# A change to a kernel

A Trainium2 kernel in raw Bass. Each change is traced through the code before it is run; then its result is given, and at the end why.

## The inputs

From the reference program:

~~~python
D_MODEL = 1024
BATCH = 1
SEQ = 512
DEPTH = 2
N_MIXERS = 2
CONV_CH = D_MODEL
CONV_KERNEL = 31
GMLP_CHUNK = 128
GMLP_GROUPS = 8
GMLP_DFF = 2 * D_MODEL
GMLP_HALF = GMLP_DFF // 2
GMLP_GROUP_CH = GMLP_HALF // GMLP_GROUPS
FFN_HIDDEN = 2816
FFN_CONV = 3
DEEPNORM_ALPHA = (2.0 * DEPTH) ** 0.25
DEEPNORM_BETA = (8.0 * DEPTH) ** -0.25
LN_EPS = 1e-5
N_CONV_LAYERS = (DEPTH + 1) // 2
N_GMLP_LAYERS = DEPTH // 2
kernel_name = "hybrid_conformer_gmlp_deepnorm"
_drawn_inputs = setup_inputs
def setup_inputs(seed: int = 0) -> dict:
    key = jax.random.key(seed)
    ks = iter(jax.random.split(key, 32))
    def nrm(shape, std):
        return jax.random.normal(next(ks), shape, jnp.float32) * std
    def xavier_out(shape):
        fan_in, fan_out = shape[-2], shape[-1]
        return nrm(shape, DEEPNORM_BETA * (2.0 / (fan_in + fan_out)) ** 0.5)
    na, nb, d = N_CONV_LAYERS, N_GMLP_LAYERS, D_MODEL
    inp = {}
    inp["x"] = nrm((BATCH, SEQ, d), 1.0)
    inp["conv_w_in"] = nrm((na, d, 2 * CONV_CH), d ** -0.5)
    inp["conv_b_in"] = nrm((na, 2 * CONV_CH), 0.02)
    inp["conv_w_dw"] = nrm((na, CONV_KERNEL, CONV_CH), CONV_KERNEL ** -0.5)
    inp["conv_b_dw"] = nrm((na, CONV_CH), 0.02)
    inp["conv_ln_g"] = 1.0 + nrm((na, CONV_CH), 0.05)
    inp["conv_ln_b"] = nrm((na, CONV_CH), 0.02)
    inp["conv_w_out"] = xavier_out((na, CONV_CH, d))
    inp["conv_b_out"] = nrm((na, d), 0.02)
    inp["gmlp_w_in"] = nrm((nb, d, GMLP_DFF), d ** -0.5)
    inp["gmlp_b_in"] = nrm((nb, GMLP_DFF), 0.02)
    inp["gmlp_ln_g"] = 1.0 + nrm((nb, GMLP_HALF), 0.05)
    inp["gmlp_ln_b"] = nrm((nb, GMLP_HALF), 0.02)
    inp["gmlp_w_s"] = nrm((nb, GMLP_GROUPS, GMLP_CHUNK, GMLP_CHUNK), 0.5 * GMLP_CHUNK ** -0.5)
    inp["gmlp_b_s"] = 1.0 + nrm((nb, GMLP_GROUPS, GMLP_CHUNK), 0.1)
    inp["gmlp_w_out"] = xavier_out((nb, GMLP_HALF, d))
    inp["gmlp_b_out"] = nrm((nb, d), 0.02)
    inp["ffn_w_up"] = nrm((DEPTH, d, 2 * FFN_HIDDEN), d ** -0.5)
    inp["ffn_b_up"] = nrm((DEPTH, 2 * FFN_HIDDEN), 0.02)
    inp["ffn_w_dw"] = nrm((DEPTH, FFN_CONV, 2 * FFN_HIDDEN), FFN_CONV ** -0.5)
    inp["ffn_b_dw"] = nrm((DEPTH, 2 * FFN_HIDDEN), 0.02)
    inp["ffn_w_down"] = xavier_out((DEPTH, FFN_HIDDEN, d))
    inp["ffn_b_down"] = nrm((DEPTH, d), 0.02)
    inp["norm1_g"] = 1.0 + nrm((DEPTH, d), 0.05)
    inp["norm1_b"] = nrm((DEPTH, d), 0.02)
    inp["norm2_g"] = 1.0 + nrm((DEPTH, d), 0.05)
    inp["norm2_b"] = nrm((DEPTH, d), 0.02)
    return inp
def setup_inputs(seed=0):
    import zlib
    import numpy as np
    out = dict(_drawn_inputs(seed))
    spreads = {}
    factors = {'conv_b_in': 8.0,
     'conv_b_dw': 6.127,
     'conv_ln_g': 4.127,
     'conv_ln_b': 8.0,
     'conv_b_out': 4.019,
     'gmlp_b_in': 8.0,
     'gmlp_ln_g': 8.0,
     'gmlp_ln_b': 42.643,
     'gmlp_b_out': 4.05,
     'ffn_b_up': 5.427,
     'ffn_b_dw': 5.555,
     'ffn_b_down': 2.798,
     'gmlp_b_s': 2.877}
    for name, (base, spread) in spreads.items():
        noise = np.random.default_rng([zlib.crc32(name.encode()), seed]).standard_normal(out[name].shape)
        drawn = base * np.exp(spread * noise) if base else spread * noise
        out[name] = __import__('jax').numpy.asarray(drawn.astype(out[name].dtype))
    for name, factor in factors.items():
        out[name] = (out[name] * factor).astype(out[name].dtype)
    return out
~~~

## The kernel

This version passes the check below. Parts that the changes do not touch are left out, as marked.

~~~python
import concourse.bass as bass
from concourse import mybir
P = 128
D = 1024
SEQ = 512
DEPTH = 2
NT = SEQ // P
KD = D // P
HID = 2816
KH = HID // P
KQ = KH // 2
HALF = 512
# ... lines 13 to 19 left out
UNIT = 1024
# ... lines 21 to 38 left out
LEAD = 3
FIRST = 2
SLICE = 2
# ... lines 42 to 63 left out
BY_DMA = range(LEAD + 2, U_CONV_OUT + 2)
LO_DMAS = [[LEAD + 2], [LEAD + 3], [LEAD + 4]] + [[u, u + 1] for u in range(LEAD + 5, U_CONV_OUT, 2)] + [[U_CONV_OUT], [U_CONV_OUT + 1]]
LO_DMA = {u: d for d in LO_DMAS for u in d}
HCOLS = SEQ // 2
HALVES = [slice(0, HCOLS), slice(HCOLS, SEQ)]
# ... lines 69 to 72 left out
HQ = SEQ // 2
S_FROM, S_TO = 2, 10
NS = S_TO - S_FROM
T_SLOTS = (0, 1, 3, 6)
S_ROWS, TF_ROWS, TH_ROWS = slice(0, 2), slice(2, 6), slice(6, 10)
CHUNKS = (slice(0, S_TO // 2), slice(S_TO // 2, S_TO))
# ... lines 79 to 98 left out
def build_trunk(nc, x_tm_d, x_fm_d, weights_d, params_d, rows_d, spatial_d, out_d):
# ... lines 100 to 129 left out
    xh = place("xh", [P, KD, SEQ], f32r)
    xl = place("xl", [P, KD, SEQ], f32r)
# ... lines 132 to 149 left out
    made = place("made", [P, 8, KQ, HQ], f32, h0)
    parts = place("parts", [P, 8, KQ, HQ], f32r, h0)
    def slot_of(tile, i):
        return tile[:, i, :, :]
    a11, a21, a12, a22 = [slot_of(made, i) for i in (2, 4, 5, 7)]
    a11h, a11l, a12h, a12l = [slot_of(parts, i) for i in (1, 0, 6, 3)]
    n5, n5h, n5l = slot_of(made, 4), slot_of(parts, 1), slot_of(parts, 4)
    s2, s2h, s2l = slot_of(made, 2), slot_of(parts, 6), slot_of(parts, 3)
    s4, s4h, s4l = slot_of(made, 5), slot_of(parts, 0), slot_of(parts, 5)
    v7, v7h, v7l = slot_of(made, 2), slot_of(parts, 1), slot_of(parts, 2)
    a22h, a22l = slot_of(parts, 6), slot_of(parts, 7)
    sum4h, sum4l, v2h, v2l = [parts[:, i, S_ROWS, :].rearrange("p k n -> p (k n)") for i in T_SLOTS]
# ... lines 162 to 168 stand in the diff
    p165 = [place(f"p165_{t}", [P, HALF], f32, h0 + o) for t, o in enumerate((33792, 35840))]
    at[0] = h0 + 8 * quarter
    assert at[0] <= nc.sbuf_usable_end, (at[0], nc.sbuf_usable_end)
    hend = at[0]
    at[0] = h0
    CW = PAD + SEQ
    xraw = place("xraw", [P, KD, SEQ], f32)
    glu = place("glu", [P, 2, CW], f32)
    gluh = place("gluh", [P, 2, CW], f32r)
    glul = place("glul", [P, 2, CW], f32r)
    sig = place("sig", [P, SEQ], f32)
# ... lines 180 to 197 left out
    bh = place("bh", [P, UNIT], f32r, h0 + T_SLOTS[0] * slot_size + row2)
    bl = place("bl", [P, UNIT], f32r, h0 + T_SLOTS[1] * slot_size + row2)
    scaled_up = place("scaled_up", [P, D], f32, h0 + T_SLOTS[2] * slot_size + row2)
    squares_up = place("squares_up", [P, D], f32, h0 + T_SLOTS[3] * slot_size + row2)
# ... lines 202 to 215 left out
    ps = nc.alloc_psum_tensor("ps", [P, 8, 512], f32)
    sem = nc.alloc_semaphore
# ... lines 218 to 235 left out
    x_hi = sem("x_hi")
    x_lo = sem("x_lo")
# ... lines 238 to 272 left out
    g_in = sem("g_in")
    v_in = sem("v_in")
    tap = sem("tap")
    LATER = FTAPS - 1
    PAD_TAPS = 2 * 2 * LATER
    tapb_ok = sem("tapb_ok")
    t_sum = sem("t_sum")
    t_hi = sem("t_hi")
    t_lo = sem("t_lo")
    s_sum = sem("s_sum")
    s_hi = sem("s_hi")
    s_lo = sem("s_lo")
# ... lines 285 to 292 stand in the diff
    h_lo = sem("h_lo")
    w_copied = [sem(f"w_copied{i}") for i in range(KQ)]
    w_sum = [sem(f"w_sum{j}") for j in range(AHEAD)]
    a_sum = sem("a_sum")
    s4_sum = sem("s4_sum")
    v7_sum = sem("v7_sum")
    a_hi = sem("a_hi")
    a_lo = sem("a_lo")
    p3_end = sem("p3_end")
    u_ok = sem("u_ok")
    q_ok = sem("q_ok")
    q_add = sem("q_add")
# ... lines 305 to 325 left out
    XC = X0 + 2 * KD
    XN = [XC + 2 * NT * (n + 1) for n in range(3)]
# ... lines 328 to 336 left out
    B0 = [0, 0, 4, 4]
    B1 = [4, 4, 0, 0]
    def split_at(u):
# ... lines 340 to 345 left out
        if u >= LATE:
            k = slice(2 * (u - LATE), 2 * (u - LATE) + 2)
            return xh[:, k, :].rearrange("p k n -> p (k n)"), xl[:, k, :].rearrange("p k n -> p (k n)")
# ... lines 349 to 378 left out
    def strassen_pair(u):
        for layer in range(DEPTH):
            i, c = divmod(u - U_UP[layer], 4)
            if S_FROM <= i < S_TO and c >= 2:
                return layer * NS + i - S_FROM, c
# ... lines 384 to 386 left out
    def quarter_of(x, k, t):
        return x[:, 4 * k:4 * k + 4, t * HQ:(t + 1) * HQ]
    def group(g):
        return slice(g * GROUP, min((g + 1) * GROUP, KQ))
    def products_at(n):
        return B0[n], B0[n] + 2, B1[n], B1[n] + 2, B0[n], B0[n] + 2, B1[n] + 2
# ... lines 393 to 403 left out
        for layer in range(DEPTH):
# ... lines 405 to 414 left out
    def _(eng):
# ... lines 416 to 423 left out
        for k in range(KD):
            if k % SLICE == 0:
                cols = slice(k * P, (k + SLICE) * P)
                eng.dma_start(raw[:, 0:FIRST, cols], weights_d[0:FIRST, :, cols].rearrange("o p n -> p o n")
# ... lines 428 to 462 left out
    def _(eng):
# ... lines 464 to 477 left out
        eng.affine_select(out=ident[:, :], in_=ident[:, :], compare_op=ALU.not_equal, fill=1.0, base=0,
                          pattern=[[-1, P]], channel_multiplier=1).then_inc(const_ok, 1)
# ... lines 480 to 490 left out
        def add_last(h, first, last):
            j = KD - 1
            for i in range(first, last):
# ... lines 494 to 498 left out
        def diagonals(j, first, last):
            n = last - first
            c = j * TAPS + PE_FROM[j] + first
            for dst, src, o in ((diagh, par, C_CDW_W), (diagl, dwl, 0)):
                w = src[:, o + c:o + c + n].rearrange("p (n o) -> p n o", o=1).broadcast_to([P, n, P])
                ins = eng.affine_select(out=dst[:, first:last, :], in_=w, compare_op=ALU.is_equal, fill=0.0,
# ... lines 505 to 509 left out
        eng.affine_select(out=diagf[1][:, 0:n, :], in_=w, compare_op=ALU.is_equal, fill=0.0,
                          base=0, pattern=[[0, n], [-1, P]], channel_multiplier=1).then_inc(diag_p, 1)
# ... lines 512 to 517 left out
        lo(LEAD + 2)
        add_products(0, range(4, 6))
        lo(LEAD + 3)
# ... lines 521 to 523 left out
        for j in range(1, KD):
            if j < KD - 1:
                lo(2 * j + LEAD + 1 if j > 1 else LEAD + 4)
# ... lines 527 to 542 left out
        first, second = slice(0, HALF), slice(HALF, UNIT)
# ... lines 544 to 548 left out
        def summed_weights(layer):
# ... lines 550 to 561 left out
            for step in range(5 * KQ):
# ... lines 563 to 567 left out
                if phase == 0:
                    eng.wait_ge(w_copied[i], 16 * 3 * (layer + 1))
                    issue(i, to[i, :, first], w2[i, :, first], ALU.add)
                    issue(i, to[KQ + i, :, second], w2[i, :, second], ALU.add)
                elif phase == 1:
                    issue(i, to[i, :, second], to[i, :, first])
# ... lines 574 to 581 left out
        def fourth_sum(to, i):
            return to[2 * KQ + i // 2, :, second if i % 2 else first]
        def up_sums(layer):
            eng.wait_ge(x_lo, XN[2 * layer])
# ... lines 586 to 592 left out
        eng.affine_select(out=wsraw[:, :, :], in_=wsraw[:, :, :], compare_op=ALU.is_ge, fill=0.0,
                          base=0, pattern=[[0, GROUPS], [1, P]], channel_multiplier=-1).then_inc(ws_m, 1)
# ... lines 595 to 604 left out
        eng.tensor_scalar(veps[:, t:t + 1], sqs[:, t:t + 1], 1.0 / D, eps_gap, ALU.mult, ALU.subtract).then_inc(eps_ok, 1)
        root(k, t, 1)
    @block.scalar
    def _(eng):
        def his(units):
            for u in units:
                if u < UNITS:
                    wait_split(eng, u)
                    eng.wait_ge(raw_in[u % RAW], loads_of(u % RAW) + u // RAW * 16)
                    eng.activation(split_at(u)[0], raw[:, u % RAW, :], ACT.Copy).then_inc(w_hi, 1)
                    if u in BY_DMA:
                        eng.activation(split_at(u)[1], raw[:, u % RAW, :], ACT.Copy, scale=-1.0).then_inc(w_neg, 1)
# ... lines 617 to 625 left out
        for k in range(KD):
            if k % SLICE == 0:
                s = k // SLICE
                eng.wait_ge(first_in[s], 16)
                ins = eng.activation(slice_of(wh, s), slice_of(raw, s), ACT.Copy)
                ins.then_inc(first_hi, 1) if k + SLICE < KD else ins.then_inc(w_hi, FIRST)
            eng.wait_ge(xfm_in[k], 16)
            eng.activation(xh[:, k, :], xraw[:, k, :], ACT.Copy).then_inc(x_hi, 1)
        his(range(FIRST, LEAD + 1))
        eng.wait_ge(par_in, 16)
        eng.wait_ge(const_ok, 3)
        def diagonals(j, taps):
            for q in taps:
                c = j * TAPS + PE_FROM[j] + q
                w = par[:, C_CDW_W + c:C_CDW_W + c + 1]
                if j < KD - 1:
                    if j > 2 and q < PE_TAPS[j - 2]:
                        eng.wait_ge(dw_pe, j - 2)
                    last = eng.activation(diagf[j % 2][:, q, :], ident[:, :], ACT.Copy, scale=w)
                else:
                    eng.wait_ge(dw_ok, 2)
                    eng.activation(diagh[:, q, :], ident[:, :], ACT.Copy, scale=w)
                    last = eng.activation(diagl[:, q, :], ident[:, :], ACT.Copy, scale=dwl[:, c:c + 1])
                diag_left[j] -= 1
                if diag_left[j] == 0:
                    last.then_inc(diag, 1)
        def begun(j, k, bank):
# ... lines 653 to 655 left out
            eng.activation(ps[:, bank, :], glu[:, j % 2, k:k + SEQ], ACT.Copy, scale=par[:, c:c + 1]).then_inc(own_ok, 1)
        def products(j, first, last):
            for i in range(first, last):
# ... lines 659 to 669 left out
                eng.activation(dst, glu[:, j % 2, k:k + SEQ], ACT.Copy, scale=par[:, c:c + 1]).then_inc(gp_prod, 1)
        def last_products(h, first, last):
            j = KD - 1
            for i in range(first, last):
# ... lines 674 to 687 left out
                eng.activation(dst, glu[:, j % 2, k:k + HCOLS], ACT.Copy, scale=par[:, c:c + 1]).then_inc(gp_prod, 1)
        def ct_out(j):
            eng.wait_ge(ct_pe, j + 1)
            eng.activation(ctm[:, :, j * P:(j + 1) * P],
                           ps[:, CT, :].rearrange("p (t n) -> p t n", t=NT), ACT.Copy).then_inc(ct_ok, 1)
        def last_ct_out(h):
            eng.wait_ge(ct_stat, h + 1)
            eng.activation(ctm[:, h * HT:(h + 1) * HT, D - P:D],
                           ps[:, CT, HALVES[h]].rearrange("p (t n) -> p t n", t=HT), ACT.Copy).then_inc(ct_ok, 1)
# ... lines 697 to 710 left out
        his([LEAD + 1, LEAD + 2])
        products(0, 4, 5)
        his([LEAD + 3])
# ... lines 714 to 716 left out
        his([LEAD + 4])
        for j in range(1, CHAINED):
# ... lines 719 to 724 left out
            if j == 2:
                eng.wait_ge(bo1_in, 16)
                eng.activation(brow[:, :], brow[:, :], ACT.Copy, scale=1.0 / ALPHA).then_inc(bo1_ok, 1)
# ... lines 728 to 733 left out
            his([2 * j + LEAD + 3])
            products(j, GP_TAPS[j] - 1, GP_TAPS[j])
            if j + 1 < CHAINED:
                his([2 * j + LEAD + 4])
# ... lines 738 to 752 left out
        eng.activation(gluh[:, 1, PAD:CW], glu[:, 1, PAD:CW], ACT.Copy).then_inc(glu_hi, 1)
# ... lines 754 to 757 left out
        his([U_CONV_OUT + 1])
        ct_out(KD - 2)
        last_products(1, 4, LAST_GP[1])
        his([U_CONV_OUT + 2])
        last_ct_out(0)
        ahead = {3: U_CONV_OUT + 3, 11: U_CONV_OUT + 4, 13: U_CONV_OUT + 5, 15: U_CONV_OUT + 6}
        for i in range(2 * KD):
            h, k = divmod(i, KD)
            eng.wait_ge(zt, i + 1)
            if i >= 2:
                eng.wait_ge(x_lo, X0 + i - 1)
# ... lines 769 to 771 left out
            eng.activation(xh[:, k, HALVES[h]], slb[:, i % 2, HALVES[h]], ACT.Copy).then_inc(x_hi, 1)
            if i == 6:
                last_ct_out(1)
            if i in ahead:
                his([ahead[i]])
        his(range(U_CONV_OUT + 7, U_UP0 + 2))
        eng.wait_ge(res0_ok, 16 * NT)
        row(brow[:, :], R_BO2, bo_in)
        def squared(n, t):
            eng.wait_ge(mean_ok, n * NT + t + 1)
            eng.activation(squares_at[n][:, :], res[:, t, :], ACT.Square, bias=negm[:, t:t + 1],
                           accum_out=sqs[:, t:t + 1]).then_inc(sq_ok, 1)
        def block_hi(n, t, q):
# ... lines 785 to 790 stand in the diff
                    block_hi(n, t - 1, 0)
                squared(n, t)
# ... lines 793 to 798 stand in the diff
                block_hi(n, NT - 1, 0)
                block_hi(n, NT - 1, 1)
        def ffn_up(layer, u0, bank0):
            first_tap = PAD_TAPS * (layer + 1) + 2 * LATER * KH * layer
            slot0 = IN_RING.index(u0 + RING) % RING
            if layer == 0:
                eng.wait_ge(tapb_ok, 2)
            other = 4 - bank0
            x_bank, y_bank = ps[:, bank0 + 3, 0:HQ], ps[:, bank0 + 2, 0:HQ]
            z_second = ps[:, other + 1, 0:HQ]
            two, three = [(slot0 + c) % RING for c in (2, 3)]
            raw2, raw3 = [(u0 + c) % RAW for c in (2, 3)]
            m0 = layer * NS - S_FROM
            pads = ((gpad, g_in), (vpad, v_in))
            in_banks = (ps[:, other + 2, :], ps[:, other + 3, :])
            in_sbuf = (gacc[:, :], vacc[:, :])
            def ahead(i, c):
                slot, part = (slot0 + c + LEAD) % RING, (u0 + c + LEAD) % RAW
                eng.wait_ge(w_used, i * 4 + (u0 + c + LEAD - RING + 1))
                eng.wait_ge(raw_in[part], i * 16 + loads_of(part) + 16 * ((u0 + c + LEAD) // RAW))
                eng.activation(wh[:, slot, :], raw[:, part, :], ACT.Copy).then_inc(w_hi, 1)
# ... lines 820 to 839 left out
            def high(i, q):
                eng.wait_ge(pr, i * 2 + (q + layer * KH + 1))
                h, f = ((a11h, a11), (a12h, a12))[q]
                eng.activation(h[:, bass.ds(i, 1), :], f[:, bass.ds(i, 1), :], ACT.Copy).then_inc(h_hi, 1)
            def regular(i, split, accs, last=False):
                for q in range(2):
                    split(2 * q)
                    started(i, q, 0, accs)
                    split(2 * q + 1)
                    started(i, q, 1, accs)
                    gate(i, q, accs)
                if last:
                    for q in range(2):
                        high(i, q)
            def kept(v, t, bank):
                eng.activation(held[v][t], bank, ACT.Copy).then_inc(snap, 1)
            def second(i):
                eng.wait_ge(raw_in[raw3], i * 16 + loads_of(raw3) + 16 * ((u0 + 3) // RAW))
                eng.activation(v2h, raw[:, raw3, HALF:UNIT], ACT.Copy).then_inc(w_hi, 1)
            def token_parts(js):
                for j in js:
                    eng.wait_ge(t_sum, T_SUMS * layer + T_ENDS[j])
                    eng.activation(t_h[j], t_f[j], ACT.Copy).then_inc(t_hi, 1)
            def strassen(i, more, between=None):
                eng.wait_ge(w_used, i * 4 + u0)
                eng.wait_ge(s_sum, i * 4 + (4 * m0 + 2))
                eng.activation(wh[:, three, :], raw[:, raw3, :], ACT.Copy).then_inc(s_hi, 1)
                eng.wait_ge(s_sum, i * 4 + (4 * m0 + 3))
                eng.activation(sum2h[:, :], raw[:, raw2, 0:HALF], ACT.Copy).then_inc(s_hi, 1)
                eng.wait_ge(s_sum, i * 4 + (4 * m0 + 4))
                eng.activation(sum4h, raw[:, raw2, HALF:UNIT], ACT.Copy).then_inc(s_hi, 1)
                started(i, 0, 0, in_banks)
                if between:
                    between()
                ahead(i, 1)
                started(i, 0, 1, in_banks)
                eng.wait_ge(st_pe, i * 5 + (5 * m0 + 1))
                kept(0, 0, x_bank)
                gate(i, 0, in_banks)
                ahead(i, 2)
                eng.wait_ge(st_pe, i * 5 + (5 * m0 + 2))
                kept(1, 1, y_bank)
                eng.wait_ge(st_pe, i * 5 + (5 * m0 + 3))
                kept(0, 1, x_bank)
                ahead(i, 3)
                eng.wait_ge(st_pe, i * 5 + (5 * m0 + 4))
                kept(1, 0, z_second)
                if more:
                    second(i + 1)
                products_read(i, 1)
                for v, (buf, signal) in enumerate(pads):
                    eng.wait_ge(st_rd, i * 4 + (4 * m0 + 2 * v + 2))
                    eng.activation(in_banks[v], buf[:, FPAD:], ACT.Identity, scale=par[:, bass.ds(newest_at(i, 1, v), 1)],
                                   bias=par[:, bass.ds(column(i, 1, v) + C_FDW_B, 1)]).then_inc(signal, 1)
                gate(i, 1, in_banks)
            def first_strassen(c):
                ahead(S_FROM - 1, c)
                if c == 0:
                    eng.wait_ge(bo_in, 16 * (2 * layer + 1))
# ... lines 899 to 905 stand in the diff
                    eng.wait_ge(pr, 2 * S_TO + layer * KH)
                if c in (1, 3):
# ... lines 908 to 916 stand in the diff
            regular(KQ - 1, highs, in_sbuf, True)
        def ffn_down(layer, n, u0, rows):
            def hi_of(to, of, g):
                eng.activation(to[:, group(g), :], of[:, group(g), :], ACT.Copy).then_inc(a_hi, 1)
            for i in range(3 * KQ):
                his([u0 + LEAD + i])
                if i == ROWS_AT:
                    rows()
                if i == KQ:
                    eng.wait_ge(c_rd, READS * layer + R_P1 + 2)
                    eng.activation(p16[:, :, :], ps[:, B0[n]:B0[n] + 2, :], ACT.Copy).then_inc(u_ok, 1)
# ... lines 928 to 945 left out
            if n == 3:
                eng.wait_ge(norm_in, 32 * 4)
                eng.wait_ge(q_ok, 4 * DEPTH)
                eng.activation(ps[:, GROW_BANK:GROW_BANK + 2, :], grow[:, :].rearrange("p (b n) -> p b n", b=2),
                               ACT.Copy).then_inc(grow_ok, 1)
            his([u0 + 3 * KQ + 3])
            if n == 3:
                his([u0 + 3 * KQ + 4, u0 + 3 * KQ + 5])
            squared(n, 0)
            if n < 3:
                his([u0 + 3 * KQ + 4])
            eng.wait_ge(sq_ok, n * NT + 1)
            squared(n, 1)
            if n < 3:
                his([u0 + 3 * KQ + 5])
                his([U_GV, U_GV + 1])
                block_hi(n, 0, 0)
                block_hi(n, 0, 1)
                his([U_GV + 2, U_GV + 3])
# ... lines 965 to 999 left out
        for h in range(2):
            for t in range(NT):
                eng.wait_ge(v_ev, h * NT + t + 1)
                eng.activation(vtm[:, t, h * HALF:(h + 1) * HALF], vtm[:, t, h * HALF:(h + 1) * HALF], ACT.Gelu).then_inc(v_gelu, 1)
                if h == 0:
                    his([U_GV + 4 + t])
            if h == 0:
                row(glb[:, :], R_GLB, gm_in)
                his(range(U_GU, U_GU + LEAD))
        his([U_GU + LEAD])
        eng.wait_ge(ws_m, 1)
        eng.activation(wsp[:, :, 0, :], wsraw[:, :, :], ACT.Copy).then_inc(ws_hi, 1)
# ... lines 1012 to 1014 left out
        for j in range(KD - 1):
            gelu_u(j)
            his([U_GU + 4 + j])
            if j < NT:
                eng.wait_ge(v_n, j + 1)
                eng.activation(vh[:, j, :], vtm[:, j, :], ACT.Copy).then_inc(v_hi, 1)
        eng.wait_ge(res_ok, NT)
        row(brow[:, :], R_BO4, bo_in)
        for g in range(GROUPS):
# ... lines 1024 to 1026 left out
            eng.activation(xh[:, g, :], uu[:, g, :], ACT.Copy).then_inc(us_hi, 1)
            if g == 0:
                gelu_u(KD - 1)
            if g == 1:
                his([U_GOUT + 3])
            if g % 2 and g >= 3:
                his([U_GOUT + 4 + (g - 3) // 2])
        his(range(U_GOUT + 7, U_UP1 + 2))
# ... lines 1035 to 1038 left out
    def _(eng):
        def los(units):
            for u in units:
                if u < UNITS:
# ... lines 1043 to 1045 left out
                    eng.tensor_tensor(l, raw[:, u % RAW, :], h.bitcast(f32), ALU.subtract).then_inc(w_lo, 1)
# ... lines 1047 to 1054 left out
        for k in range(KD):
            if k % SLICE == 0:
# ... lines 1057 to 1061 left out
                ins = eng.tensor_tensor(slice_of(wl, s), slice_of(raw, s), slice_of(wh, s).bitcast(f32), ALU.subtract)
                ins.then_inc(first_lo, 1) if k + SLICE < KD else ins.then_inc(w_lo, FIRST)
            eng.wait_ge(x_hi, k + 1)
            eng.tensor_tensor(xl[:, k, :], xraw[:, k, :], xh[:, k, :].bitcast(f32), ALU.subtract).then_inc(x_lo, 1)
# ... lines 1066 to 1068 left out
        eng.tensor_tensor(dwl[:, :], par[:, C_CDW_W:C_CDW_W + KD * TAPS], dwh[:, :].bitcast(f32), ALU.subtract).then_inc(dw_ok, 1)
# ... lines 1070 to 1075 left out
        def gated_low(j):
            eng.wait_ge(glu_hi, j + 2 - KD)
            eng.tensor_tensor(glul[:, j % 2, PAD:CW], glu[:, j % 2, PAD:CW], gluh[:, j % 2, PAD:CW].bitcast(f32),
                              ALU.subtract).then_inc(glu_lo, 1)
# ... lines 1080 to 1102 left out
        los([LEAD])
        n = None
        begun_of = {(0, SUMS[0]): 1, (0, CHAIN[0]): 2, (CHAINED, SIXTH[0]): CHAINED + 2, (CHAINED, SIXTH[1]): CHAINED + 3}
        for j in range(CHAINED + 1):
            chain = chain_of(j)
            for i, (k, bank) in enumerate(chain):
                c = C_CDW_W + j * TAPS + k
                if j == 0 and i == UNIT_4_AT:
                    los([LEAD + 1])
# ... lines 1112 to 1134 left out
        for bank in SIXTH:
# ... lines 1136 to 1141 left out
        eng.scalar_tensor_tensor(out=cbuf[:, j % 2, :], in0=gsum[:, j % 2, :], scalar=par[:, c:c + 1],
                                 in1=ps[:, CHAIN[j % 2], :], op0=ALU.add, op1=ALU.add).then_inc(conv_c, 1)
        def stats_of(h, part, first, last):
            for t in range(h * HT, (h + 1) * HT):
                stat(eng.bn_stats(stats[:, t, part, :], ctm[:, t, first:last]))
# ... lines 1147 to 1164 left out
        def normalized(h, part):
            for t in range(h * HT, (h + 1) * HT):
                c = ctm[:, t, ZC_PARTS[part] * P:ZC_PARTS[part + 1] * P]
                eng.tensor_scalar(c, c, mv[:, t, 0:1], rstd[:, t:t + 1], ALU.subtract, ALU.mult).then_inc(zc, 1)
        def own_taps(h):
# ... lines 1170 to 1183 left out
            half = gsum[:, j % 2, HALVES[h]]
            for part in own:
                n = stat(eng.tensor_tensor(half, part, half, ALU.add))
# ... lines 1187 to 1201 left out
        for i in range(2 * KD):
            h, k = divmod(i, KD)
            eng.wait_ge(x_hi, X0 + i + 1)
            eng.tensor_tensor(xl[:, k, HALVES[h]], slb[:, i % 2, HALVES[h]], xh[:, k, HALVES[h]].bitcast(f32),
                              ALU.subtract).then_inc(x_lo, 1)
# ... lines 1207 to 1225 left out
        def half_sum(n, t, h):
            r = res[:, t, h * HALF:(h + 1) * HALF]
            bank = (B1 if h else B0)[n] + t
# ... lines 1229 to 1239 left out
        def second_half(n, t, u_end):
# ... lines 1241 to 1255 left out
            last = n == 3 and t == NT - 1
            for c in ((slice(0, HALF), slice(HALF, D)) if last else (slice(0, D),)):
                eng.scalar_tensor_tensor(out=res[:, t, c], in0=scaled_at[n][:, c], scalar=rstd[:, t:t + 1], in1=brow_n[:, c],
                                         op0=ALU.mult, op1=ALU.add).then_inc(x_ok, 1)
        def block_lo(n, t):
            for q in range(2):
                eng.wait_ge(x_hi, XC + n * 2 * NT + 2 * t + q + 1)
                eng.tensor_tensor(xl[:, 4 * q:4 * q + 4, t * P:(t + 1) * P],
                                  ps[:, B0[n] + 2 * (t % 2) + q, :].rearrange("p (k n) -> p k n", k=4),
                                  xh[:, 4 * q:4 * q + 4, t * P:(t + 1) * P].bitcast(f32), ALU.subtract).then_inc(x_lo, 1)
# ... lines 1266 to 1277 left out
        def low_row(layer, q):
            eng.wait_ge(h_hi, KH * layer + KH - 1 + q)
            h, l, f = ((a11h, a11l, a11), (a12h, a12l, a12))[q]
            row = slice(KQ - 1, KQ)
            eng.tensor_tensor(l[:, row, :], f[:, row, :], h[:, row, :].bitcast(f32), ALU.subtract).then_inc(h_lo, 1)
        def low_rows(layer, k):
            rows = CHUNKS[k]
            eng.wait_ge(h_hi, layer * KH + S_TO * (k + 1))
            for l, f, h in ((a11l, a11, a11h), (a12l, a12, a12h)):
                eng.tensor_tensor(l[:, rows, :], f[:, rows, :], h[:, rows, :].bitcast(f32), ALU.subtract).then_inc(h_lo, S_TO // 2)
        def second_difference(layer, first, last, done):
            eng.wait_ge(a_sum, 2 * KQ * layer + done)
            rows = slice(first, last)
            eng.tensor_tensor(s2[:, rows, :], n5[:, rows, :], a11[:, rows, :], ALU.subtract).then_inc(a_sum, last - first)
        def ffn_up(layer, u0, bank0):
            slot0 = IN_RING.index(u0 + RING) % RING
            first_tap = PAD_TAPS * (layer + 1) + 2 * LATER * KH * layer
            eng.wait_ge(x_ok, (2 * layer + 1) * NT)
            eng.memset(gpad[:, 0:FPAD], 0.0).then_inc(tap, PAD_TAPS // 2)
# ... lines 1297 to 1302 stand in the diff
            raw2, raw3 = [(u0 + c) % RAW for c in (2, 3)]
            m0 = layer * NS - S_FROM
            pads = ((gpad, g_in), (vpad, v_in))
            in_banks = (ps[:, other + 2, :], ps[:, other + 3, :])
            in_sbuf = (gacc[:, :], vacc[:, :])
            def ahead(i, c):
                slot, part = (slot0 + c + LEAD) % RING, (u0 + c + LEAD) % RAW
                eng.wait_ge(w_hi, i * 4 + (u0 + c + LEAD + 1))
                eng.tensor_tensor(wl[:, slot, :], raw[:, part, :], wh[:, slot, :].bitcast(f32), ALU.subtract).then_inc(w_lo, 1)
            def taps(i, q, v, accs):
                buf, signal = pads[v]
# ... lines 1314 to 1321 left out
            def product(i, q, accs):
                eng.wait_ge(tap, i * 4 * LATER + (first_tap + 2 * LATER * q + 2 * LATER))
                eng.wait_ge(gs, i * 2 + (q + layer * KH + 1))
                both = made[:, 2:5:2, bass.ds(i, 1), :] if q == 0 else made[:, 5:8:2, bass.ds(i, 1), :]
                eng.tensor_tensor(both.rearrange("p s o n -> p s (o n)"), gacc[:, :].rearrange("p (s n) -> p s n", s=2),
                                  accs[1].rearrange("p (s n) -> p s n", s=2), ALU.mult).then_inc(pr, 1)
            def difference(i):
                eng.wait_ge(pr, i * 2 + (layer * KH + 2))
                eng.tensor_tensor(n5[:, bass.ds(i, 1), :], a21[:, bass.ds(i, 1), :], a22[:, bass.ds(i, 1), :],
                                  ALU.subtract).then_inc(a_sum, 1)
            def regular(i, split, accs):
                for q in range(2):
                    split(2 * q)
                    taps(i, q, 0, accs)
                    split(2 * q + 1)
                    taps(i, q, 1, accs)
                    product(i, q, accs)
                difference(i)
# ... lines 1340 to 1343 left out
                                         op0=ALU.add, op1=ALU.add).then_inc(st_rd, 1)
            def second(i):
                eng.wait_ge(w_hi, i * 4 + (u0 + 4))
                eng.tensor_tensor(v2l, raw[:, raw3, HALF:UNIT], v2h.bitcast(f32), ALU.subtract).then_inc(w_lo, 1)
            a, b = raw[:, raw2, :], raw[:, raw3, :]
            q11, q12, q21, q22 = a[:, 0:HALF], a[:, HALF:UNIT], b[:, 0:HALF], b[:, HALF:UNIT]
            def first_sums(i):
                eng.wait_ge(w_lo, i * 4 + (u0 + 4 - len(BY_DMA)))
                eng.tensor_tensor(q22, q21, q22, ALU.add).then_inc(s_sum, 1)
                eng.tensor_tensor(q21, q11, q21, ALU.subtract).then_inc(s_sum, 1)
            def second_sums(i):
                eng.wait_ge(s_sum, i * 4 + (4 * m0 + 2))
# ... lines 1356 to 1373 stand in the diff
                    eng.wait_ge(t_hi, 4 * layer + n + 1)
                    eng.tensor_tensor(t_l[j], t_f[j], t_h[j].bitcast(f32), ALU.subtract).then_inc(t_lo, 1)
            def strassen(i, more, between=None):
                for n, (l, f, h) in enumerate(((wl[:, three, :], b, wh[:, three, :]), (sum2l[:, :], q11, sum2h[:, :]), (sum4l, q12, sum4h))):
                    eng.wait_ge(s_hi, i * 3 + (3 * m0 + n + 1))
                    eng.tensor_tensor(l, f, h.bitcast(f32), ALU.subtract).then_inc(s_lo, 1)
                taps(i, 0, 0, in_banks)
                if between:
                    between()
                ahead(i, 1)
                taps(i, 0, 1, in_banks)
                product(i, 0, in_banks)
                ahead(i, 2)
                eng.wait_ge(w_used, i * 4 + (u0 + 3))
                eng.wait_ge(snap, i * 4 + (4 * m0 + 1))
                block(i, 0, 0, z_first)
                ahead(i, 3)
                if more:
                    second(i + 1)
                eng.wait_ge(st_pe, i * 5 + (5 * m0 + 5))
                eng.wait_ge(snap, i * 4 + (4 * m0 + 3))
                block(i, 0, 1, y_bank)
                if more:
                    first_sums(i + 1)
                eng.wait_ge(w_used, i * 4 + (u0 + 4))
                eng.wait_ge(snap, i * 4 + (4 * m0 + 4))
                block(i, 1, 1, x_bank)
                block(i, 1, 0, x_bank)
                if more:
                    second_sums(i + 1)
                taps(i, 1, 0, in_banks)
                taps(i, 1, 1, in_banks)
                product(i, 1, in_banks)
                difference(i)
# ... lines 1408 to 1427 stand in the diff
            def last_tiles(c):
                ahead(KQ - 1, c)
                if c == 2:
                    low_rows(layer, 0)
            regular(KQ - 1, last_tiles, in_sbuf)
        def mean_of(n, t):
            eng.tensor_scalar(negm[:, t:t + 1], sums[:, t, 0:1], sums[:, t, 1:2], -1.0 / D, ALU.add, ALU.mult).then_inc(mean_ok, 1)
        def scaled_of(n, t, c):
            if n < 3:
                return scaled_at[n][:, c]
            b = LAST_SCALED[t]
            return ps[:, b:b + 2, :].rearrange("p b n -> p (b n)")[:, c]
        def centred(n, t):
# ... lines 1441 to 1451 left out
            eng.scalar_tensor_tensor(out=scaled_of(n, t, slice(0, D)), in0=res[:, t, :], scalar=negm[:, t:t + 1], in1=g,
                                     op0=ALU.add, op1=ALU.mult).then_inc(nrm, 1)
        def normed(n, t):
            eng.wait_ge(nrm, n * NT + t + 1)
            eng.wait_ge(rstd_ok, ROOTS + n * NT + t + 1 + (NT if n >= 2 else 0))
            last = n == 3 and t == NT - 1
            for c in ((slice(0, HALF), slice(HALF, D)) if last else (slice(0, D),)):
                eng.scalar_tensor_tensor(out=res[:, t, c], in0=scaled_of(n, t, c), scalar=rstd[:, t:t + 1], in1=brow_n[:, c],
                                         op0=ALU.mult, op1=ALU.add).then_inc(x_ok, 1)
        def ffn_down(layer, n, u0):
# ... lines 1462 to 1470 left out
            def shared_sum(t):
                r12, r22 = res[:, t, HALF:D], res[:, NT // 2 + t, HALF:D]
                r21 = res[:, NT // 2 + t, 0:HALF]
                for r, part, op in ((r12, p165[t][:, :], ALU.subtract), (r22, p165[t][:, :], ALU.subtract), (r21, p16[:, t, :], ALU.add)):
                    eng.scalar_tensor_tensor(out=r, in0=r, scalar=ALPHA, in1=part, op0=ALU.mult, op1=op).then_inc(q_add, 1)
            def lo_of_part(to, of, high, g, at):
                eng.wait_ge(a_hi, at + 1)
                eng.tensor_tensor(to[:, group(g), :], of[:, group(g), :], high[:, group(g), :].bitcast(f32),
                                  ALU.subtract).then_inc(a_lo, 1)
            for i in range(3 * KQ):
# ... lines 1481 to 1495 left out
                if i == 3 * KQ - 1:
                    if n == 3:
                        los([u0 + LEAD + i])
# ... lines 1499 to 1506 left out
                if n < 3 or i < 3 * KQ - 1:
                    los([u0 + LEAD + i])
                else:
                    los([u0 + LEAD + i + 1])
# ... lines 1511 to 1514 left out
                if i == 2 * KQ:
                    eng.wait_ge(w_used, u0 + 2 * KQ)
                    eng.wait_ge(u_ok, layer + 1)
                    for t in range(NT // 2):
                        eng.tensor_tensor(p16[:, t, :], ps[:, p6 + t, :], p16[:, t, :], ALU.add).then_inc(q_ok, 1)
                        eng.wait_ge(q_ok, 4 * layer + 2 * t + 1)
                        eng.tensor_tensor(p165[t][:, :], p16[:, t, :], ps[:, p5 + t, :], ALU.subtract).then_inc(q_ok, 1)
# ... lines 1522 to 1547 left out
            if n == 3:
# ... lines 1549 to 1570 left out
                eng.tensor_scalar(gap, shift, negm[:, NT - 1:NT], None, ALU.subtract).then_inc(last_v, 1)
                eng.wait_ge(last_v, 3)
                eng.scalar_tensor_tensor(out=eps_gap, in0=gap, scalar=gap, in1=eps_half, op0=ALU.mult,
                                         op1=ALU.subtract).then_inc(last_v, 1)
# ... lines 1575 to 1609 left out
        for h in range(2):
            for t in range(NT):
# ... lines 1612 to 1615 left out
                cols = slice(h * HALF, (h + 1) * HALF)
                eng.tensor_tensor(vtm[:, t, cols], ps[:, 4 - 4 * h + t, :], gvrow[:, cols], ALU.add).then_inc(v_ev, 1)
                if h == 0:
                    los([U_GV + 4 + t])
                if t >= 1:
                    eng.wait_ge(v_gelu, h * NT + t)
                    stat(eng.bn_stats(stats[:, t - 1, h, :], vtm[:, t - 1, cols]))
            eng.wait_ge(v_gelu, (h + 1) * NT)
            n = stat(eng.bn_stats(stats[:, NT - 1, h, :], vtm[:, NT - 1, cols]))
# ... lines 1625 to 1628 left out
        los([U_GU + LEAD])
# ... lines 1630 to 1633 left out
        for t in range(NT):
            eng.wait_ge(var_ok, ROOTS + t + 1)
            k = stat(eng.scalar_tensor_tensor(out=vtm[:, t, :], in0=vtm[:, t, :], scalar=mv[:, t, 0:1], in1=glg[:, :],
                                              op0=ALU.subtract, op1=ALU.mult))
# ... lines 1638 to 1643 left out
            eng.tensor_tensor(vl[:, t, :], vtm[:, t, :], vh[:, t, :].bitcast(f32), ALU.subtract).then_inc(v_lo, 1)
            if t == 0:
                eng.wait_ge(ws_hi, 1)
                eng.tensor_tensor(wsp[:, :, 1, :], wsraw[:, :, :], wsp[:, :, 0, :].bitcast(f32), ALU.subtract).then_inc(ws_lo, 1)
# ... lines 1648 to 1664 left out
        for g in range(GROUPS):
            eng.wait_ge(us_hi, g + 1)
            eng.tensor_tensor(xl[:, g, :], uu[:, g, :], xh[:, g, :].bitcast(f32), ALU.subtract).then_inc(us_lo, 1)
# ... lines 1668 to 1679 left out
    def _(eng):
        def up(w, bank, cols=slice(0, SEQ), tiles=range(KD)):
            w_h, w_l = w
            for k in tiles:
                a, b = w_h[:, k * P:(k + 1) * P], w_l[:, k * P:(k + 1) * P]
                eng.matmul(ps[:, bank, cols], a, xh[:, k, cols], start=(k == 0), stop=False)
                eng.matmul(ps[:, bank, cols], a, xl[:, k, cols], start=False, stop=False)
                mm = eng.matmul(ps[:, bank, cols], b, xh[:, k, cols], start=False, stop=(k == KD - 1))
            return mm
        def down(u, c, t, bank, st_h, st_l, k, first, last):
# ... lines 1690 to 1692 left out
            eng.matmul(ps[:, bank + t, :], s_h, w_h, start=first, stop=False)
            eng.matmul(ps[:, bank + t, :], s_h, w_l, start=False, stop=False)
            return eng.matmul(ps[:, bank + t, :], s_l, w_h, start=False, stop=last)
        def down_by_k(u0, n, bank, st_h, st_l, k0, kn, before=None):
# ... lines 1697 to 1705 left out
        def down_by_block(u0, n, bank, st_h, st_l, k0, kn, after, before=None):
# ... lines 1707 to 1725 left out
        def first_units():
            for k in range(KD):
                s, cols = k // SLICE, slice(k * P, (k + 1) * P)
# ... lines 1729 to 1734 left out
                for u in range(FIRST):
                    eng.matmul(ps[:, u, :], wh[:, u, cols], xh[:, k, :], start=(k == 0), stop=False)
# ... lines 1737 to 1741 left out
                for u in range(FIRST):
                    eng.matmul(ps[:, u, :], wl[:, u, cols], xh[:, k, :], start=False, stop=False)
                eng.wait_ge(x_lo, k + 1)
                for u in range(FIRST):
                    mm = eng.matmul(ps[:, u, :], wh[:, u, cols], xl[:, k, :], start=False, stop=(k == KD - 1))
# ... lines 1747 to 1811 left out
            if k in ZC_PARTS:
                eng.wait_ge(zc, HT * (h * (len(ZC_PARTS) - 1) + ZC_PARTS.index(k) + 1))
            if i >= 2:
                eng.wait_ge(sl, i - 1)
            for t in range(HT):
                mm = eng.transpose(ps[:, FM[i % 2], t * P:(t + 1) * P], ctm[:, h * HT + t, k * P:(k + 1) * P], ident[:, :])
            mm.then_inc(zt, 1)
        last_taps(0, {11: lambda: to_tm(KD - 2)})
        last_taps(1, {3: lambda: last_to_tm(0), 15: lambda: to_fm(0), 17: lambda: to_fm(1)})
        def block_fm(n, t):
            eng.wait_ge(x_ok, n * NT + t + 1)
# ... lines 1823 to 1828 stand in the diff
                    mm = eng.transpose(ps[:, B0[n] + 2 * (t % 2) + q, k * P:(k + 1) * P],
                                       res[:, t, (4 * q + k) * P:(4 * q + k + 1) * P], ident[:, :])
                mm.then_inc(xt, 1)
        def after(n):
            def f(t):
                if t > 0 and n < 3:
                    block_fm(n, t - 1)
            return f
        def wait_x(n, t):
            eng.wait_ge(x_lo, XC + n * 2 * NT + 2 * (t + 1))
        def made_at(i):
            if i + 2 == KD:
# ... lines 1841 to 1844 left out
        for i in range(2 * KD):
# ... lines 1846 to 1851 left out
            eng.wait_ge(x_lo, X0 + i + 1)
            for t in range(h * HT, (h + 1) * HT):
                mm = down(u, c, t, 0, xh, xl, k, k == 0, k == KD - 1)
# ... lines 1855 to 1858 left out
        down_by_block(U_CONV_OUT + 4, 4, 4, xh, xl, 0, KD, after(0))
        def ffn(layer, n, u_up, u_down):
            mid = SEQ // 2
            wait_x(n - 1, 1)
            for c in range(3):
# ... lines 1864 to 1866 left out
                up(split_at(u_up + c), B1[n - 1] + c, slice(0, mid))
            wait_x(n - 1, NT - 1)
            for c in range(4):
                eng.wait_ge(*lo_of(u_up + c))
                up(split_at(u_up + c), B1[n - 1] + c, slice(mid if c < 3 else 0, SEQ)).then_inc(w_used, 1)
            slot0 = IN_RING.index(u_up + RING) % RING
            bank0, other = B1[n - 1], B0[n - 1]
            x_bank, y_bank = ps[:, bank0 + 3, 0:HQ], ps[:, bank0 + 2, 0:HQ]
            z_first, z_second = ps[:, other, 0:HQ], ps[:, other + 1, 0:HQ]
            m0 = layer * NS - S_FROM
            two, three = [(slot0 + c) % RING for c in (2, 3)]
            b11, b21, b22 = [[quarter_of(x, k, t) for x in (xh, xl)] for k, t in ((0, 0), (1, 0), (1, 1))]
            b_t = [(t_h[j], t_l[j]) for j in range(4)]
            first, second = slice(0, HALF), slice(HALF, UNIT)
# ... lines 1881 to 1892 left out
            def strassen_units(i, begins=False):
                eng.wait_ge(w_lo, i * 4 + (u_up + 3 - len(BY_DMA)))
                eng.wait_ge(v_in, i * 2 + KH * layer)
                part(x_bank, wh[:, two, first], wl[:, two, first], b11, True).then_inc(st_pe, 1)
                part(z_first, wh[:, two, second], wl[:, two, second], b21, True).then_inc(w_used, 1)
# ... lines 1898 to 1910 left out
                part(y_bank, sum4h, sum4l, b22, False).then_inc(st_pe, 1)
                eng.wait_ge(snap, i * 4 + (4 * m0 + 3))
                part(x_bank, wh[:, three, first], wl[:, three, first], b_t[2], False).then_inc(w_used, 1)
            with eng.Fori(1, S_FROM) as i:
                for c in range(4):
                    regular_unit(i, c)
            for c in range(2):
                regular_unit(S_FROM, c)
            strassen_units(S_FROM, True)
            with eng.Fori(S_FROM + 1, S_TO) as i:
# ... lines 1921 to 1927 left out
            def product(u, c, bank, h, l, i, first, last):
                w_h, w_l = split_at(u)
                cols = slice(c * HALF, (c + 1) * HALF)
                for t in range(NT // 2):
                    s_h, s_l = h[:, i, t * P:(t + 1) * P], l[:, i, t * P:(t + 1) * P]
                    eng.matmul(ps[:, bank + t, :], s_h, w_h[:, cols], start=first, stop=False)
                    eng.matmul(ps[:, bank + t, :], s_h, w_l[:, cols], start=False, stop=False)
                    mm = eng.matmul(ps[:, bank + t, :], s_l, w_h[:, cols], start=False, stop=last)
# ... lines 1936 to 1963 left out
            def fourth(i, tiles):
                u = u_down + 3 * KQ + i // 2
                h, l = split_at(u)
                cols = slice(i % 2 * HALF, (i % 2 + 1) * HALF)
# ... lines 1968 to 1970 left out
                for t in tiles:
                    s_h, s_l = a22h[:, i, t * P:(t + 1) * P], a22l[:, i, t * P:(t + 1) * P]
                    eng.matmul(ps[:, p4 + t, :], s_h, h[:, cols], start=(i == 0), stop=False)
                    eng.matmul(ps[:, p4 + t, :], s_h, l[:, cols], start=False, stop=False)
                    mm = eng.matmul(ps[:, p4 + t, :], s_l, h[:, cols], start=False, stop=(i == KQ - 1))
# ... lines 1976 to 2003 left out
        down_by_block(U_GV, 4, 4, xh, xl, 0, KD, last_block, lambda t: wait_x(1, t))
        down_by_k(U_GV + 4, 4, 0, xh, xl, 0, KD)
# ... lines 2006 to 2033 left out
        down_by_k(U_GOUT, 4, 4, xh, xl, 0, KD, gated)
        down_by_block(U_GOUT + 4, 4, 0, xh, xl, 0, KD, after(2))
        ffn(1, 3, U_UP1, U_DOWN1)
    block.__exit__(None, None, None)
def kernel(**inputs):
# ... lines 2039 to 2046 left out
    def interleaved(first, second):
        return np.stack([up_units(first), up_units(second)], 1).reshape(-1, P, UNIT)
    cin, gin = a["conv_w_in"][0], a["gmlp_w_in"][0]
    units = [interleaved(cin[:, D:], cin[:, :D]), down_units(a["conv_w_out"][0])]
    for layer in range(DEPTH):
# ... lines 2052 to 2086 left out
~~~

## The check

Each version is built for the chip and then run in the instruction-level simulator with its race detector on. The run must end, and the outputs must be finite and agree with the reference within bounds. A version can fail by a data race, a semaphore race, a deadlock, NaN or inf, wrong values, a read of memory that it has not written, or a refusal by the build. The simulator fills memory that was never written with NaN and refuses most reads of bytes that still belong to an earlier tile.

## Change 1, to the kernel above

~~~diff
--- before.py
+++ after.py
@@ -162,7 +162,7 @@
     t_f = [made[:, i, TF_ROWS, :] for i in T_SLOTS]
     t_l = [parts[:, i, TF_ROWS, :] for i in T_SLOTS]
     t_h = [parts[:, i, TH_ROWS, :] for i in T_SLOTS]
-    t_part = [made[:, i, TH_ROWS, :] for i in T_SLOTS]
+    x_f = [made[:, i, TH_ROWS, :] for i in T_SLOTS[2:]]
     (g_first, g_second), (v_first, v_second) = [[made[:, i, KQ - 1, :] for i in pair] for pair in (T_SLOTS[:2], T_SLOTS[2:])]
     held = ((g_first, g_second), (v_first, v_second))
     p16 = place("p16", [P, 2, HALF], f32, s0 + 8192)
@@ -285,8 +285,9 @@
     st_pe = sem("st_pe")
     snap = sem("snap")
     st_rd = sem("st_rd")
-    T_SUMS = 10
-    T_ENDS = (3, 5, 10, 7)
+    x_kept = sem("x_kept")
+    T_SUMS = 6
+    T_ENDS = (2, 4, 6, 5)
     gs = sem("gs")
     pr = sem("pr")
     h_hi = sem("h_hi")
@@ -785,6 +786,9 @@
             eng.wait_ge(xt, 2 * (n * NT + t) + q + 1)
             eng.activation(xh[:, 4 * q:4 * q + 4, t * P:(t + 1) * P],
                            ps[:, B0[n] + 2 * (t % 2) + q, :].rearrange("p (k n) -> p k n", k=4), ACT.Copy).then_inc(x_hi, 1)
+        def block_kept(n, t, q):
+            eng.activation(x_f[q][:, :, t * P:(t + 1) * P],
+                           ps[:, B0[n] + 2 * (t % 2) + q, :].rearrange("p (k n) -> p k n", k=4), ACT.Copy).then_inc(x_kept, 1)
         def norm(n):
             for t in range(NT):
                 if n < 3 and t > 0:
@@ -793,6 +797,9 @@
                 if n < 3:
                     if t > 0:
                         block_hi(n, t - 1, 1)
+                    if 0 < t <= NT // 2:
+                        block_kept(n, t - 1, 0)
+                        block_kept(n, t - 1, 1)
                     if t in (0, 2):
                         his([EARLY[n] + 2 + t // 2])
             if n < 3:
@@ -899,7 +906,6 @@
                     eng.activation(brow[:, :], brow[:, :], ACT.Copy, scale=1.0 / ALPHA).then_inc(br_ok, 1)
                 if c == 3:
                     second(S_FROM)
-                    token_parts((0, 1))
             def highs(c):
                 ahead(KQ - 1, c)
                 if c == 1:
@@ -908,9 +914,15 @@
                     rows = CHUNKS[c // 2]
                     for h, f in ((a11h, a11), (a12h, a12)):
                         eng.activation(h[:, rows, :], f[:, rows, :], ACT.Copy).then_inc(h_hi, S_TO // 2)
-            regular(0, lambda c: his([u0 + c + LEAD] if c else []), in_banks)
+            def first_tiles(c):
+                if c:
+                    his([u0 + c + LEAD])
+                if c == 3:
+                    token_parts((3, 2))
+            token_parts((0, 1))
+            regular(0, first_tiles, in_banks)
             regular(S_FROM - 1, first_strassen, in_banks)
-            strassen(S_FROM, True, lambda: token_parts((3, 2)))
+            strassen(S_FROM, True)
             with eng.Fori(S_FROM + 1, S_TO - 1) as i:
                 strassen(i, True)
             strassen(S_TO - 1, False)
@@ -1297,6 +1309,18 @@
             eng.memset(vpad[:, 0:FPAD], 0.0).then_inc(tap, PAD_TAPS // 2)
             eng.wait_ge(tap, first_tap)
             other = 4 - bank0
+            half = NT // 2
+            eng.wait_ge(x_kept, NT * (layer + 1))
+            for j, q, f, needs in ((0, 0, x_f[0], 0), (1, 1, t_f[0], 2)):
+                for t in range(half):
+                    cols = slice(t * P, (t + 1) * P)
+                    if needs:
+                        eng.wait_ge(t_sum, T_SUMS * layer + t + 1)
+                    eng.tensor_tensor(t_f[j][:, :, cols], ps[:, other + 2 * t + q, :].rearrange("p (k n) -> p k n", k=4),
+                                      f[:, :, cols], ALU.subtract).then_inc(t_sum, 1)
+            eng.wait_ge(t_sum, T_SUMS * layer + 4)
+            eng.tensor_tensor(t_f[3], x_f[1], t_f[1], ALU.subtract).then_inc(t_sum, 1)
+            eng.tensor_tensor(t_f[2], t_f[1], x_f[0], ALU.subtract).then_inc(t_sum, 1)
             x_bank, y_bank = ps[:, bank0 + 3, 0:HQ], ps[:, bank0 + 2, 0:HQ]
             z_first = ps[:, other, 0:HQ]
             two, three = [(slot0 + c) % RING for c in (2, 3)]
@@ -1356,18 +1380,6 @@
                 eng.tensor_tensor(q11, q22, q11, ALU.subtract).then_inc(s_sum, 1)
                 eng.wait_ge(s_sum, i * 4 + (4 * m0 + 3))
                 eng.tensor_tensor(q12, q12, q11, ALU.subtract).then_inc(s_sum, 1)
-            b11, b21, b12, b22 = [[quarter_of(x, k, t).bitcast(f32) for x in (xh, xl)] for k, t in ((0, 0), (1, 0), (0, 1), (1, 1))]
-            token_sums = ((t_f[0], b12[0], b11[0], ALU.subtract, 0), (t_part[0], b12[1], b11[1], ALU.subtract, 0),
-                          (t_f[0], t_f[0], t_part[0], ALU.add, 2),
-                          (t_f[1], b22[0], t_f[0], ALU.subtract, 3), (t_f[1], t_f[1], b22[1], ALU.add, 4),
-                          (t_f[3], b21[0], t_f[1], ALU.subtract, 5), (t_f[3], t_f[3], b21[1], ALU.add, 6),
-                          (t_f[2], b22[0], b12[0], ALU.subtract, 0), (t_part[2], b22[1], b12[1], ALU.subtract, 0),
-                          (t_f[2], t_f[2], t_part[2], ALU.add, 9))
-            def token_sum(first, last):
-                for out, a, b, op, needs in token_sums[first:last]:
-                    if needs:
-                        eng.wait_ge(t_sum, T_SUMS * layer + needs)
-                    eng.tensor_tensor(out, a, b, op).then_inc(t_sum, 1)
             def token_parts(ns):
                 for n in ns:
                     j = (0, 1, 3, 2)[n]
@@ -1408,20 +1420,18 @@
             def first_strassen(c):
                 ahead(S_FROM - 1, c)
                 if c == 0:
-                    token_sum(8, 10)
+                    token_parts((3,))
                 if c == 3:
                     second(S_FROM)
                     first_sums(S_FROM)
                     second_sums(S_FROM)
-                    token_parts((0, 1))
             def first_tiles(c):
                 if c:
                     los([u0 + c + LEAD])
-                token_sum(2 * c, 2 * c + 2)
-            eng.wait_ge(x_lo, XN[2 * layer])
+                    token_parts((c - 1,))
             regular(0, first_tiles, in_banks)
             regular(S_FROM - 1, first_strassen, in_banks)
-            strassen(S_FROM, True, lambda: token_parts((2, 3)))
+            strassen(S_FROM, True)
             with eng.Fori(S_FROM + 1, S_TO - 1) as i:
                 strassen(i, True)
             strassen(S_TO - 1, False)
@@ -1823,6 +1833,8 @@
             for q in range(2):
                 if t >= 2:
                     eng.wait_ge(x_lo, XC + n * 2 * NT + 2 * (t - 2) + q + 1)
+                    if n != 1:
+                        eng.wait_ge(x_kept, n // 2 * NT + 2 * (t - 2) + q + 1)
                 elif t == 0 and q == 0:
                     eng.wait_ge(mean_ok, n * NT + 1)
                 for k in range(4):
~~~

### Trace

1. The hunks, in order.
- `t_part` becomes `x_f`, which is `made` slots 3 and 6, `TH_ROWS`.
- Adds semaphore `x_kept`; `T_SUMS` goes from 10 to 6 and `T_ENDS` becomes (2, 4, 6, 5).
- Scalar: adds `block_kept`, copying a transposed PSUM block into `x_f[q]`.
- Scalar `norm`: calls it for t = 1, 2, so blocks 0 and 1.
- Scalar `ffn_up`: `token_parts((0, 1))` moves before `regular(0)`, and (3, 2) moves to tile 3.
- Vector `ffn_up`: six sums, read from banks `other`..`other+3` and `x_f`.
- Vector: removes `token_sums`.
- Vector: respaces `token_parts`; removes the `x_lo` wait.
- PE `block_fm`: adds an `x_kept` wait for t >= 2, n != 1.

2. Memory. `made` and `parts` both start at h0. A row is 256 × 4 = 1024 bytes and a slot is 11 rows. `TF_ROWS` are rows 2-5 and `TH_ROWS` rows 6-9. `bh`, `bl`, `scaled_up` and `squares_up` are 4096 bytes each, in rows 2-5 of slots 0, 1, 3 and 6 going by `row2`. `x_f` uses rows 6-9 of slots 3 and 6, so the norm's own scratch is disjoint from it. `x_f[0]` has the bytes of `t_h[2]`, and `x_f[1]` those of `t_h[3]`. Each is [P, 4, 256]; blocks 0 and 1 fill columns 0-127 and 128-255. No space is added.

3. Is `x_f` written while an older phase still uses the bytes? `block_kept(n, t-1, q)` follows `block_hi(n, t-1, 1)` on the same engine. That waited on `xt`, and PE raised `xt` after `x_ok` for that block, so the down product and normalization of that token block came first. Convolution and gMLP activations had been consumed to build the operands of that product. The placements of the older buffers are left out. No printed line contradicts this.

4. Kept counts. For n = 0, trip t = 0 keeps nothing; t = 1 raises `x_kept` to 2, t = 2 to 4, t = 3 nothing. The downs of n = 1 and n = 3 call `squared` and `block_hi` directly from `ffn_down`, with no `block_kept` in the printed lines. For n = 2 the count goes 4 to 8. PE waits for `n // 2 * NT + 2 * (t - 2) + q + 1`: 1, 2, 3, 4 for n = 0 and 5 to 8 for n = 2. Vector waits for 4 and 8. They agree.

5. Can PE overwrite a block before it is kept? Block 2 lands in the banks of block 0, and the new wait covers exactly (0, q); block 3 likewise with (1, q). Closed.

6. Can that wait deadlock? `block_fm(0, 2)` is called by `after` at t = 3 and needs keeps 1 and 2, which scalar makes in trip 1 after `squared(0, 1)`. `block_fm(0, 3)` needs keeps 3 and 4, after `squared(0, 2)`, hence the mean of tile 2, whose down product precedes on PE. The call `his` of trip 2 comes after the keeps. No cycle.

7. Do the banks hold the right blocks when vector reads? `other` is 0 for layer 0 (B0[0]) and 4 for layer 1 (B0[2]). Bank `other + 2*t + q` was last written by block t + 2, half q. The old wait on `x_lo` at `XN[2 * layer]` was on vector's own count, so `block_lo(n, 3)` must sit earlier on vector, or the old kernel could not leave that wait. `block_lo` waits for `x_hi`, which follows `xt`. The transposed data is therefore complete without the removed wait, and `xl` is no longer read here.

8. The algebra. `t_f[0]` = b12 − b11, by columns. `t_f[1]` = b22 − `t_f[0]`. `t_f[3]` = b21 − `t_f[1]`. `t_f[2]` = `t_f[1]` − b11 = b22 − b12 + b11 − b11 = b22 − b12. These match the old table. The last carries only an extra fp32 rounding or two.

9. Counts of `t_sum` per layer: `t_f[0]` at 1, 2; `t_f[1]` at 3, 4; `t_f[3]` at 5; `t_f[2]` at 6. `T_ENDS` by j is (2, 4, 6, 5). In the j = 1 loop, t = 0 waits 1 and t = 1 waits 2, each naming its own columns of `t_f[0]`. The last pair waits 4. For layer 1 each is offset by 6. The same-engine read after write is thus covered, as the Trainium skill's VectorE page requires.

10. Does scalar overwrite `x_f` too early through `t_h`? It writes `t_h[3]` after count 5, whose instruction is the only reader of `x_f[1]`. It writes `t_h[2]` after 6, the last reader of `x_f[0]`. `t_l[0]` and `t_l[1]` replace `t_f[0]` and `t_f[1]` later on vector, after all six sums and after `t_hi`. Closed.

11. Do scalar's `started(0, 0, 0, in_banks)` and `started(0, 0, 1, in_banks)` write banks `other+2` and `other+3` under vector's new reads? `token_parts((0, 1))` now stands before `regular(0)` and waits `t_sum` 2, then 4, after which all four PSUM reads are done. PE's first up units use `bank0 + c`; `z_first` is not used until `strassen_units(S_FROM, True)`, behind `v_in` of tiles scalar only starts after this wait. Closed.

12. Order of token parts: scalar makes j = 0, 1, then 3, 2. Vector makes n = 0, 1, 2 at c = 1, 2, 3 and n = 3 in the next tile; `(0, 1, 3, 2)[n]` matches. Vector at c = 3 needs `t_hi` 3, made by scalar at its own split 3, which needs only `started(0, 1, 0)` and vector's earlier `product(0, 0)`. `his` precedes there, so `los` is served. No cycle. Vector's sums need nothing from scalar after `norm`, so scalar's early wait returns.

13. Are `bh` and `bl` still read when `t_f[0]` and `t_f[1]` are written? The old `t_f[0]` write came right after the old `x_lo` wait, before any tap, and vector reaches the new one with the same knowledge through `block_lo`. `bl` splits the same unit as `bh` by name; `split_at` is left out. `squares_up` and `scaled_up` are finished by `x_ok` at (2·layer+1)·NT.

14. Operand legality. Each new vector op has at most one PSUM input, and the output is fp32 SBUF. All start at partition 0. `block_kept` reads PSUM on ScalarE and writes fp32. Legal.

15. Do two engines meet in one bank? `block_kept(n, 0, 0)` reads bank B0[n] and `block_lo(n, 0)` reads it on vector after `x_hi`; nothing orders the two. The Trainium skill's PSUM page says ScalarE-read with VectorE-read on one bank and quadrant collides on silicon. It is read against read, so no bytes change and both are ordered before PE's next write. Whether the check counts such a pair is not shown; it remains the one real exposure.

16. Weighing: counts, aliasing, values and deadlock all close. The riskiest new access is vector's read of `ps[:, other + 2 * t + q, :]`, closed by `block_lo`'s earlier `x_hi` wait and by scalar's `token_parts((0, 1))` before `regular(0)`. If it fails, the unordered reads of step 15 come first, as a bank conflict. The forecast is a pass.

Verdict before the run: it passes the check (chance of passing: 76 in 100).

### Result

The version failed with a data race.

~~~text
PsumBankConflict: PSUM bank conflict (core 0): Activation READ(ps) and the earlier DVE READ(ps) both use PSUM bank 0, partitions 0-31, and nothing orders them: the earlier instruction is DVE instruction #251 and engine Activation is only synchronized with DVE instructions through #249.
Prior Instruction I-3871 : DVE TensorTensor wait:S[x_hi]>=25 out=[dt.float32r@xl_64_set:[[4096, 128], [512, 4], [1, 128]]] in=[dt.float32@ps_set:[[4096, 128], [1, 512]], dt.float32@xh_63_set:[[4096, 128], [512, 4], [1, 128]]] op=AluOpType.subtract  update:S[x_lo]++1
Current Instruction I-1896 : ACT Activation out=[dt.float32@made_78_set+9984:[[22528, 128], [256, 4], [1, 128]]] in=[dt.float32@ps_set:[[4096, 128], [1, 512]], 0, 1, 0] func=ActivationFunctionType.Copy  update:S[x_kept]++1
~~~

## Trying a fix

Step 15 found this pair. DVE #251 is `block_lo(0, 0)` at `S[x_hi]>=25`; the Activation raising `x_kept` is `block_kept`, synchronized only through DVE #249. Both read PSUM bank 0. Each copy must precede its `block_hi`, whose `x_hi` then releases `block_lo`, avoiding a new wait on vector.

~~~diff
--- before.py
+++ after.py
@@ -785,4 +785,6 @@
         def block_hi(n, t, q):
             eng.wait_ge(xt, 2 * (n * NT + t) + q + 1)
+            if n != 1 and t < NT // 2:
+                block_kept(n, t, q)
             eng.activation(xh[:, 4 * q:4 * q + 4, t * P:(t + 1) * P],
                            ps[:, B0[n] + 2 * (t % 2) + q, :].rearrange("p (k n) -> p k n", k=4), ACT.Copy).then_inc(x_hi, 1)
@@ -798,7 +800,4 @@
                     if t > 0:
                         block_hi(n, t - 1, 1)
-                    if 0 < t <= NT // 2:
-                        block_kept(n, t - 1, 0)
-                        block_kept(n, t - 1, 1)
                     if t in (0, 2):
                         his([EARLY[n] + 2 + t // 2])
~~~

Scalar now runs the copy after the `xt` wait and before the instruction that raises `x_hi`, so `block_lo` follows both scalar reads. This covers both halves of blocks 0 and 1 for n = 0 and n = 2. The `x_kept` totals stay 4 and 8, and no wait is added, so no new cycle arises. The remaining risk is a left-out buffer under `x_f`, or a later fault that this conflict hid. A pass is likely. Chance of passing: 83 in 100.

The patched version passed the check.

The pass confirms that placing each copy behind `xt` and ahead of the `x_hi` increment orders the reads for both halves; the patched version was not run on a chip. It cures the fault. `block_lo` now starts after the copy too. "Each copy must precede its `block_hi`" is too strong: a copy ordered after `block_lo` would also do. PE's added `x_kept` wait is now implied by its `x_lo` wait; removing it was not run.

## Why change 1 failed

The rule is in the Trainium skill's PSUM page: two engines on the same bank × quadrant at once collide, "reads against reads included". Before the change, scalar read each block once, in `block_hi`; the `x_hi` wait put vector's read after it, and PE's `x_lo` wait protected the rewrite. The change put a second scalar read, `block_kept`, after the `x_hi` increment that releases vector's read. A chip could be harmed too: the page measured ScalarE-read against VectorE-read raising the error and returning wrong data on overlap.

The trace in hindsight. Step 15 named the right pair and called it the one real exposure, and step 16 said that it would fail first, but step 15 discounted it on a false ground. It said "It is read against read, so no bytes change", and treated the check's view as unknown. The page that it cites also states that colliding reads mostly return wrong data. That was available before the run, so "nothing orders the two" should have decided the forecast.

The step also tried only q = 0 of token block 0. `block_kept` contains no wait at all, so q = 1 and t = 1 needed the same question. Step 4 also says that the down of n = 3 calls `block_hi`; in the printed lines those calls stand under `if n < 3:`, which does not change its counts.

Step 5 closed PE's overwrite correctly, but PE's `x_kept` wait orders nothing between scalar and vector. Step 16 then listed vector's later reads of `ps[:, other + 2 * t + q, :]` as the riskiest access. Those are ordered; the riskiest access was scalar's second read.

To carry over. When a change adds a read of a PSUM bank on one engine, find what orders it against every other engine's read of that bank and quadrant, not only against writes. On trn2 two reads of one bank and quadrant by different engines at the same time already collide.
